# A change to a kernel

A Trainium2 kernel in raw Bass. Each change is traced through the code before it is run; then its result is given, and at the end why.

## The inputs

From the reference program:

~~~python
D_MODEL = 1024
BATCH = 1
SEQ = 512
DEPTH = 1
HEAD_DIM = 64
N_HEADS_NSA = 8
N_KV_NSA = 2
GROUP_NSA = N_HEADS_NSA // N_KV_NSA
N_HEADS_DIL = 8
ROPE_THETA = 500000.0
ROPE_DIM = HEAD_DIM // 4
CMP_BLOCK = 32
CMP_STRIDE = 16
CMP_HIDDEN = 256
SLC_BLOCK = 64
SLC_TOPK = 16
WIN_NSA = 512
DIL_CONFIGS = ((128, 1), (512, 4), (2048, 16))
BAND_BLOCK = 128
SLC_CHUNK = 64
N_EXPERTS = 32
TOP_K = 4
D_FF = D_MODEL
SWIGLU_LIMIT = 7.0
SWIGLU_ALPHA = 1.702
RMS_EPS = 1e-6
NEG_INF = -1e30
FORCE_SCORE = 1e9
Q_NSA = N_HEADS_NSA * HEAD_DIM
KV_NSA = N_KV_NSA * HEAD_DIM
Q_DIL = N_HEADS_DIL * HEAD_DIM
MIX_WIDTH = Q_NSA + Q_DIL
IN_WIDTHS = (Q_NSA, KV_NSA, KV_NSA, KV_NSA, KV_NSA, KV_NSA, KV_NSA, 3 * N_HEADS_NSA, Q_DIL, Q_DIL, Q_DIL)
IN_WIDTH = sum(IN_WIDTHS)
IN_SPLITS = tuple(int(s) for s in np.cumsum(IN_WIDTHS)[:-1])
SCALE = HEAD_DIM ** -0.5
kernel_name = "hybrid_nsa_dilated_moe_layer"
_drawn_inputs = setup_inputs
def setup_inputs(seed: int = 0) -> dict:
    key = jax.random.key(seed)
    ks = jax.random.split(key, 26)
    f32 = jnp.float32
    L = DEPTH
    def nrm(k, shape, scale):
        return jax.random.normal(k, shape, f32) * scale
    def gain(k, shape):
        return 1.0 + 0.05 * jax.random.normal(k, shape, f32)
    start = jax.random.randint(ks[2], (BATCH, 1), 0, 2048, jnp.int32)
    return {
        "x": nrm(ks[0], (BATCH, SEQ, D_MODEL), 1.0),
        "c": nrm(ks[1], (BATCH, D_MODEL), 1.0),
        "positions": start + jnp.arange(SEQ, dtype=jnp.int32)[None, :],
        "w_ada": nrm(ks[3], (L, D_MODEL, 6 * D_MODEL), D_MODEL ** -0.5),
        "b_ada": nrm(ks[4], (L, 6 * D_MODEL), 0.02),
        "g_pre_mix": gain(ks[5], (L, D_MODEL)),
        "g_post_mix": gain(ks[6], (L, D_MODEL)),
        "g_pre_ffn": gain(ks[7], (L, D_MODEL)),
        "g_post_ffn": gain(ks[8], (L, D_MODEL)),
        "w_in": nrm(ks[9], (L, D_MODEL, IN_WIDTH), D_MODEL ** -0.5),
        "cmp_pos": nrm(ks[10], (L, CMP_BLOCK, HEAD_DIM), 0.1),
        "w_cmp_k1": nrm(ks[11], (L, CMP_BLOCK * HEAD_DIM, CMP_HIDDEN), (CMP_BLOCK * HEAD_DIM) ** -0.5),
        "w_cmp_k2": nrm(ks[12], (L, CMP_HIDDEN, HEAD_DIM), CMP_HIDDEN ** -0.5),
        "w_cmp_v1": nrm(ks[13], (L, CMP_BLOCK * HEAD_DIM, CMP_HIDDEN), (CMP_BLOCK * HEAD_DIM) ** -0.5),
        "w_cmp_v2": nrm(ks[14], (L, CMP_HIDDEN, HEAD_DIM), CMP_HIDDEN ** -0.5),
        "g_out_nsa": gain(ks[15], (L, Q_NSA)),
        "g_out_dil": gain(ks[16], (L, Q_DIL)),
        "w_o": nrm(ks[17], (L, MIX_WIDTH, D_MODEL), MIX_WIDTH ** -0.5),
        "w_router": nrm(ks[18], (L, D_MODEL, N_EXPERTS), D_MODEL ** -0.5),
        "b_router": nrm(ks[19], (L, N_EXPERTS), 0.01),
        "w_up": nrm(ks[20], (L, N_EXPERTS, D_MODEL, 2 * D_FF), D_MODEL ** -0.5),
        "b_up": nrm(ks[21], (L, N_EXPERTS, 2 * D_FF), 0.02),
        "w_down": nrm(ks[22], (L, N_EXPERTS, D_FF, D_MODEL), D_FF ** -0.5),
        "b_down": nrm(ks[23], (L, N_EXPERTS, D_MODEL), 0.02),
    }
def setup_inputs(seed=0):
    import zlib
    import numpy as np
    out = dict(_drawn_inputs(seed))
    spreads = {}
    factors = {'b_up': 6.024, 'b_down': 8.0}
    for name, (base, spread) in spreads.items():
        noise = np.random.default_rng([zlib.crc32(name.encode()), seed]).standard_normal(out[name].shape)
        drawn = base * np.exp(spread * noise) if base else spread * noise
        out[name] = __import__('jax').numpy.asarray(drawn.astype(out[name].dtype))
    for name, factor in factors.items():
        out[name] = (out[name] * factor).astype(out[name].dtype)
    return out
~~~

## The kernel

This version passes the check below. Parts that the changes do not touch are left out, as marked.

~~~python
from contextlib import ExitStack
import numpy as np
import concourse.bass as bass
from concourse import mybir
ALU = mybir.AluOpType
ACT = mybir.ActivationFunctionType
AX = mybir.AxisListType
F32 = mybir.dt.float32
BF16 = mybir.dt.bfloat16
I32 = mybir.dt.int32
U32 = mybir.dt.uint32
P = 128
SEQ = 512
D = 1024
NT = SEQ // P
# ... lines 16 to 22 left out
SLOTS = 32
# ... lines 24 to 28 left out
MAX_CH = 104
N_CYC = 10
N_PART = 4 * N_CYC + 2
C_ID, C_QUART, C_SEL4, C_KEEP = 0, 128, 129, 130
C_TRI, C_MB, C_MULT, C_CM, C_CV, C_US, C_INVF = 130, 258, 770, 1282, 1410, 1538, 1666
C_PCOL, C_TOK, C_KEYC, C_THIRD, C_ORD, C_SPLIT, C_KEYR, C_I96, C_LESS, C_ALL = 1675, 1676, 1677, 1678, 1679, 1680, 1681, 1713, 1818, 1820
# ... lines 35 to 44 left out
def shape_constants():
# ... lines 46 to 52 left out
        mult = (dist >= 0) * ((dist <= 128).astype(int) + (dist % 4 == 0) + (dist % 16 == 0))
# ... lines 54 to 65 left out
    t[:, C_TOK] = 4 * (P - p)
# ... lines 67 to 69 left out
    t[:, C_I96:C_I96 + MAX_CH + 1] = np.arange(MAX_CH + 1)[None]
# ... lines 71 to 73 left out
    quarter = p // SLOTS
    t[:, C_QUART] = 4 * SEQ + quarter
    return t
def hybrid_layer(nc, a, out):
# ... lines 78 to 85 left out
    xn2_d = nc.dram_tensor("xn2_rows", (4 * SEQ, D // 4), F32).ap()
    x2_d = nc.dram_tensor("x2_rows", (SEQ, D), F32).ap()
    acc_d = nc.dram_tensor("token_sums", (SEQ, D), F32).ap()
# ... lines 89 to 92 left out
    with ExitStack() as ctx:
        W_ALL = 53200
        arena = ctx.enter_context(nc.sbuf_tensor("arena", [P, W_ALL], F32))
        ps = ctx.enter_context(nc.psum_tensor("ps", [P, 8, 512], F32))
        def sem(name):
            return ctx.enter_context(nc.semaphore(name))
        def take(at, *shape, parts=P, dt=F32):
            n = int(np.prod(shape))
            v = arena[0:parts, at:at + (n if dt in (F32, I32, U32) else n // 2)]
            if dt != F32:
                v = v.bitcast(dt)
            if len(shape) > 1:
                names = "abcd"[:len(shape)]
                v = v.rearrange(f"p ({' '.join(names)}) -> p {' '.join(names)}",
                                **{k: s for k, s in zip(names[1:], shape[1:])})
            return v
        def bc(ap, axis, n):
            v = ap.unsqueeze(axis)
            shape = list(v.shape)
            shape[axis] = n
            return v.broadcast_to(shape)
# ... lines 114 to 121 left out
        qraw, qrot, qdil, kdil = [take(16384 + 2048 * n, 4, SEQ) for n in range(4)]
        kslc, kwin = take(24576, 2, SEQ), take(25600, 2, SEQ)
        kc = take(26624, 4, SEQ)
        blk = take(30720, 16, 4, 32)
        hT = take(32768, KT, SEQ)
# ... lines 127 to 130 left out
        osq = take(4096, KT, SEQ)
        probs = take(26624, 4, 2, SEQ)
# ... lines 133 to 139 left out
        cur = [KEEP_AT]
        def put(*shape, parts=P, dt=F32):
            n = int(np.prod(shape))
            v = take(cur[0], *shape, parts=parts, dt=dt)
            cur[0] += n if dt in (F32, I32, U32) else (n + 1) // 2
            return v
        ck = put(C_KEEP)
        ident = ck[:, C_ID:C_ID + P]
        bsel = put(3, 4, SLOTS, dt=BF16)
        ab2 = put(16)
        ctab = put(3 * N_PART + 1, parts=1, dt=I32)
        fin = put(20)
# ... lines 152 to 158 stand in the diff
        sw_g, sw_s, act = put(2, P), put(2, P), put(2, P)
        actT = put(2, 4, SLOTS)
        repl = act.rearrange("p y n -> p (y n)").bitcast(BF16).rearrange("p (i n) -> p i n", n=P)
        in_chunk = take(cur[0], 16, MAX_CH, dt=BF16)
        row_all = take(cur[0] + 8 * MAX_CH, MAX_CH, parts=SLOTS, dt=I32)
        ybuf = put(D)[SLOTS:2 * SLOTS, :]
        gate_all = put(MAX_CH)
# ... lines 166 to 172 stand in the diff
        kcT, vc4 = put(2, 2, 32), put(2, HD)
        sc8 = put(3, 4, 8)
        zero = put(512)
        assert cur[0] <= W_ALL - 1, cur[0]
        cur[0] = PRE_AT
        trib, cm_b, mb_b = put(P, dt=BF16), put(P, dt=BF16), put(512, dt=BF16)
        V_AT = cur[0]
        v_slc, v_win = put(NT, P), put(NT, P)
        negm, lsum, scl = put(96), put(96), put(4, 4)
        sg = put(NT, 24)
        vt, modc, posT, vp = put(88), put(48), put(16), put(3, KT)
        ab1 = put(16)
        posi, posf = put(NT, dt=I32), put(NT)
        ang, trig, rk = put(NT, 8), put(2, NT, 8), put(2, NT, 8)
        brow = put(32)
        st, orstd = put(6, 8), put(8)
        wr, ones_f = put(KT, 32), put(P)
        ROUTE_AT = PRE_AT + TILE
        CF_AT = ROUTE_AT - (C_PCOL - C_KEEP)
        assert cur[0] <= CF_AT, cur[0]
        cf = take(CF_AT, C_ALL - C_KEEP)
        cur[0] = CF_AT + C_ALL - C_KEEP
        def const(at, n):
# ... lines 196 to 201 stand in the diff
        yrow = [take(CF_AT, D), take(V_AT, D)]
        ygain = take(MOE_AT + 256, D)
        assert cur[0] <= KEEP_AT, cur[0]
        pT = pbuf.rearrange("p (s h) k -> p s h k", h=2)
        gbm = ptb[:, 0:2, :].rearrange("p a b -> p (a b)")
        vr = pbuf[0:88, 0, 0:P]
        cposr = pbuf[0:16, 1, 0:P]
        mrow = pbuf[:, 2:4, :]
        rope_t = ptb[:, 0:2, :].rearrange("p a (b c) -> p (a b) c", c=256)
        mod_row = ptb[0:1, 2, :]
        silu_c = ptb[:, 2, 0:KT * 32].rearrange("p (j n) -> p j n", n=32)
        diag = pbuf[:, 0, :].rearrange("p (a b) -> p a b", b=P)
        lg = take(R_AT, NT, 32)
        top8, idx8 = take(R_AT + 128, NT, 8), take(R_AT + 160, NT, 8, dt=U32)
        eidx = take(R_AT + 192, NT, TOP_K)
        onehot = take(R_AT + 256, 16, 32)
        maskb = take(R_AT + 768, NT, 32, dt=BF16)
        key_r, key_c, n_c, less, more, start_c = [take(R_AT + 864 + n, *w, parts=32) for n, w in
                                                  ((0, (32,)), (32, (1,)), (33, (1,)), (34, (1,)), (35, (1,)), (36, (2,)))]
        above, at_rank, later, later2, next1 = [take(R_AT + 902 + 16 * n, 32, parts=32, dt=BF16) for n in range(5)]
        at_pos = [take(R_AT + 982 + 21 * n, N_PART, parts=32, dt=BF16) for n in range(2)]
        before_pos = [take(R_AT + 1024 + 22 * n, N_PART + 2, parts=32, dt=BF16) for n in range(2)]
        n_b = [take(R_AT + 1068 + 64 * n, P, parts=32, dt=BF16) for n in range(2)]
        xgT_words, turned_words = [v.rearrange("p k s -> p (k s)") for v in (xgT, turned)]
        flat_e, over = [xgT_words[:, P * n:P * (n + 1)].rearrange("p (i e) -> p i e", e=32) for n in range(2)]
        off, jump, first_n = [turned_words[:, 32 * n:32 * (n + 1)] for n in range(3)]
        prod = take(R_AT + 1280, 16, 32)
# ... lines 229 to 236 stand in the diff
        result, squared = take(FIN_AT + 2 * TILE, NT, D), take(FIN_AT + 3 * TILE, D)
        x2fin, gbf_fin = take(FIN_AT + 4 * TILE, NT, D), take(FIN_AT + 5 * TILE, D)
        RING = [(("ada", 0), 0), (("ada", 2), 2), (("in", 0), 1), (("ada", 1), 0), (("ada", 3), 2), (("ada", 4), 0),
                (("in", 1), 2), (("ada", 5), 0), (("ada", 6), 1), (("in", 2), 0), (("ada", 7), 1), (("in", 3), 2),
                (("ada", 8), 1), (("ada", 9), 0), (("ada", 10), 1), (("ada", 11), 0), (("in", 4), 1), (("c1", 0), 2),
                (("in", 5), 0), (("wo", 0), 0), (("wo", 1), 1)]
        ADA_AT = {m: n for n, m in enumerate((0, 2, 1, 3, 4, 5, 6, 7, 8, 9, 10, 11))}
        at_ring = {item: n for n, (item, slot) in enumerate(RING)}
        IN_COLS = [(0, 512), (512, 1024), (1024, 1304), (1304, 1816), (1816, 2328), (2328, 2840)]
        def ring_view(n):
            (kind, m), slot = RING[n]
            v = ring[slot]
# ... lines 249 to 257 left out
        def width(u):
            return P * sum(i + 1 for i, _ in units[u][2])
        def span(i, at):
            return slice(P * at, P * (at + i + 1))
        def stat(u, i):
            ty, pr, _ = units[u]
# ... lines 264 to 275 left out
        bconst, repl_ready, bias_split, bias_out = [sem(n) for n in ("bconst", "repl_ready", "bias_split", "bias_out")]
# ... lines 277 to 287 left out
            sem(n) for n in ("sc_ps", "sc_in", "sc_exp", "pc_ready", "pc_tr", "pc_sb")]
        qk_done, neg_ready, exp_done, scl_ready, scaled_act, scaled_pool = [
            sem(n) for n in ("qk_done", "neg_ready", "exp_done", "scl_ready", "scaled_act", "scaled_pool")]
        tr_done, pt_dve, pt_act, pv_done, o_ev, o_sq = [
            sem(n) for n in ("tr_done", "pt_dve", "pt_act", "pv_done", "o_ev", "o_sq")]
        sq_added, osum_ps, orstd_ready, y_nsa, y_sum, yg_ready = [
            sem(n) for n in ("sq_added", "osum_ps", "orstd_ready", "y_nsa", "y_sum", "yg_ready")]
        diag_ready, diag_ps, wo_ps, x2_ready, x2_out, xn2_out, logit_ps, mask_ready, count_ps, ctab_ready = [
            sem(n) for n in ("diag_ready", "diag_ps", "wo_ps", "x2_ready", "x2_out", "xn2_out", "logit_ps",
                             "mask_ready", "count_ps", "ctab_ready")]
        gx_in, gx_out = sem("gx_in"), sem("gx_out")
        tile_in = [[sem(f"tile_in{par}{n}") for n in range(6)] for par in range(2)]
        tile_used = [sem(f"tile_used{n}") for n in range(6)]
# ... lines 301 to 308 stand in the diff
        glu_ready, sig_ready, act_ready, y_ready, turn = [
            sem(n) for n in ("glu_ready", "sig_ready", "act_ready", "y_ready", "pool_turn")]
        actT_ready = [sem("actT_ready0"), sem("actT_ready1")]
        written, gate_ready, gate_ps, gate_sb, row_idx_moved, rows_zero, filled = [
            sem(n) for n in ("written", "gate_ready", "gate_ps", "gate_sb", "row_idx_moved", "rows_zero", "filled")]
        FILLED = 16
        up_ps = [sem("up_ps0"), sem("up_ps1")]
        fin_in = [sem(f"fin_in{i}") for i in range(NT)]
        out_done, tail_chain = sem("out_done"), sem("tail_chain")
        fin_dve = sem("fin_dve")
        PJ = {n: NT * n for n in range(6)}
        def pj_bank(t):
            return 4 + t if t < NT else t % 2
        GROUPS = [("qraw", j) for j in range(4)] + [("qrot", j) for j in range(4)] + \
                 [("dup", j) for j in range(6)] + [("kwin", j) for j in range(2)] + \
                 [("qdil", j) for j in range(4)] + [("kdil", j) for j in range(4)]
        at_group = {g: n for n, g in enumerate(GROUPS)}
        NORM_X, NORM_O = range(2)
        SQ_X, SQ_ALL = 4, 4 + 3 * NT
        def y_norm(i):
            return 3 + 2 * i, SQ_X + 3 * i + 2
        def h_norm(i):
            return 4 + 2 * i, SQ_X + 3 * i + 3
        NORM_ALL = 2 + 2 * NT
# ... lines 333 to 339 stand in the diff
        block = ctx.enter_context(nc.Block())
        @block.sync
        def _(sp):
            sp.dma_start(cvec[:, :], c_d.rearrange("a (p j) -> (a p) j", j=KT)).then_inc(c_in, 16)
            for i in range(NT):
                sp.dma_start(xs[:, i, :], x_d[i * P:(i + 1) * P, :]).then_inc(x_in, 16)
            sp.dma_start(ck, consts[:, 0:C_KEEP]).then_inc(consts_in, 16)
            vecs = [("b_ada", 48), ("g_pre_mix", 8), ("g_post_mix", 8), ("g_pre_ffn", 8), ("g_post_ffn", 8),
                    ("g_out_nsa", 4), ("g_out_dil", 4)]
            row = 0
            for name, n in vecs:
                sp.dma_start(vr[row:row + n, :], a[name].rearrange("l (r q) -> (l r) q", q=P)).then_inc(vec_in, 16)
# ... lines 352 to 357 left out
            def load_rows():
# ... lines 359 to 362 left out
                sp.dma_start(brow[:, :], a["b_router"].broadcast_to([P, 32])).then_inc(wr_in, 16)
# ... lines 364 to 406 left out
            sp.wait_ge(bconst, BCONST)
            fill = halves.rearrange("(r p) n -> p r n", p=P)
            for half in range(2):
                sp.dma_start(fill[:, 4 * half:4 * half + 4], bc(zero, 1, 4)).then_inc(filled, 16)
# ... lines 411 to 432 left out
                return sp.value_load(ctab[0:1, bass.ds(q + table, 1)] if not isinstance(q, int)
                                     else ctab[0:1, q + table:q + table + 1], min_val=lo, max_val=hi)
            sp.wait_ge(bias_out, 96)
            sp.wait_ge(bconst, BCONST)
            load_bias(2, 1)
            load_bias(0, 0)
            sp.wait_ge(tile_tr, TILE_2 + 2 * NT)
            sp.wait_ge(x2_out, 16 * NT)
            load_tile(3, 0, 0)
            sp.wait_ge(logit_ps, NT + 1)
            load_tile(2, 0, 0)
            sp.wait_ge(xn2_out, 16 * NT)
# ... lines 445 to 451 stand in the diff
                used = of_place(FIRST, done, 1, MAX_CH)
                if par:
                    load_bias(slot, e)
                for n in range(6):
                    sp.wait_ge(tile_used[n], used)
                    if not par and n == 4:
                        load_bias(slot, e)
                    load_tile(n, par, e)
            with sp.Fori(0, N_CYC) as cyc:
                load_expert(cyc * 4 + 2, cyc * 4 + 1, 1, 1)
                load_expert(cyc * 4 + 4, cyc * 4 + 3, 1, 3)
                load_expert(cyc * 4 + 5, cyc * 4 + 4, 0, 0)
            sp.wait_ge(gbf_out, 16)
            total = of_place(FIRST, N_PART, N_PART, MAX_CH - 3)
            sp.wait_ge(tile_used[5], of_place(FIRST, N_PART - 1, N_PART - 1, MAX_CH - 4))
            sp.dma_start(gbf_fin, gbf_d).then_inc(x2_back, 16)
            sp.dma_start(x2fin, x2_d.rearrange("(i p) n -> p i n", p=P)).then_inc(x2_back, 16)
            sp.wait_ge(written, total * 16 + FILLED)
# ... lines 470 to 477 left out
        def _(pool):
# ... lines 479 to 481 left out
            pool.memset(onesb, 1.0).then_inc(bconst, 1)
            pool.memset(ones_f, 1.0).then_inc(bconst, 1)
            pool.memset(biasw, 0.0).then_inc(bconst, 1)
            pool.memset(zero, 0.0).then_inc(bconst, 1)
# ... lines 486 to 494 left out
            for part in range(3):
                up_rows = bass.AP(bias_d.tensor, bias_d.offset + part * 256,
                                  [[36 * 256, N_EXP], [6 * 256, 4], [3 * 256, 2], [1, 256]])
                down_rows = bass.AP(bias_d.tensor, bias_d.offset + (24 + part) * 256,
                                    [[36 * 256, N_EXP], [3 * 256, 4], [1, 256]])
                pool.dma_start(up_rows, bias_b[:, part, 0:512]).then_inc(bias_out, 16)
                pool.dma_start(down_rows, bias_b[:, part, 512:768]).then_inc(bias_out, 16)
            pool.wait_ge(pos_in, 32)
            pool.wait_ge(consts_in, 16)
            pool.tensor_copy(identb, ident).then_inc(bconst, 1)
            for dst, at, n in ((trib, C_TRI, P), (usb, C_US, P), (mb_b, C_MB, 512), (cm_b, C_CM, P),
                               (expb[:, 0:1], C_PCOL, 1)):
# ... lines 507 to 512 stand in the diff
            pool.memset(blk[:, :, :, 31:32], 0.0).then_inc(blk_zero, 1)
            def add_squares(pr):
                if pr % 4:
                    dst = osq[:, pr // 4 * 4, :]
                    pool.wait_ge(o_sq, pr + 1)
                    pool.tensor_tensor(dst, dst, osq[:, pr, :], ALU.add).then_inc(sq_added, 1)
                    pool.wait_ge(sq_added, pr - pr // 4)
            for u, (ty, pr, rows) in enumerate(units):
                pool.wait_ge(scl_ready, u + 1)
                for n, (i, at) in enumerate(rows):
                    pb = probs[:, u % 4, 1, span(i, at)]
                    ins = pool.tensor_scalar(pb, pb, scl[:, u % 4, 2 * n + 1:2 * n + 2], None, ALU.mult)
# ... lines 525 to 530 left out
            for i in range(NT):
                pool.tensor_scalar(repl[0:32, i].rearrange("p (g s) -> p g s", g=4), bc(ident[0:32, 0:32], 1, 4),
                                   4.0 * P * (NT - i) if i else 1.0, None, ALU.mult).then_inc(repl_ready, 1)
            pool.memset(xg_in, 0.0).then_inc(rows_zero, 1)
            pool.tensor_copy(idxs, const(C_PCOL, 1)[0:SLOTS]).then_inc(row_idx_moved, 1)
            pool.wait_ge(rows_zero, 1)
            pool.wait_ge(row_idx_moved, 1)
            def scatter(sums, rows):
                pool.indirect_dma_start(sums, bass.IndirectOffsetOnAxis(idxs, 0), rows, None,
                                        bounds_check=SEQ - 1, oob_is_err=False, compute_op=ALU.add).then_inc(written, 16)
            pool.wait_ge(filled, 32)
            scatter(halves, zero[0:SLOTS, :])
            pool.wait_ge(xn2_out, 16 * NT)
# ... lines 544 to 552 stand in the diff
                gather(gidx_all[:, c:c + 1])
            pool.wait_ge(ctab_ready, 1)
            total = pool.value_load(ctab[0:1, FIRST + N_PART:FIRST + N_PART + 1], min_val=N_PART, max_val=MAX_CH - 3)
            def add_rows(c):
                pool.wait_ge(written, c * 16 + FILLED)
                pool.sem_inc(turn, 1)
                pool.tensor_copy(idxs, row_all[:, bass.ds(c, 1)]).then_inc(row_idx_moved, 1)
                pool.wait_ge(row_idx_moved, c + 2)
                pool.sem_inc(turn, 1)
# ... lines 562 to 568 stand in the diff
                pool.tensor_copy(idxg, gidx_all[:, bass.ds(c + 3, 1)]).then_inc(idx_moved, 1)
                pool.wait_ge(idx_moved, c + 1)
                pool.wait_ge(xg_turned, c + 3)
                pool.sem_inc(turn, 1)
                gather(idxg)
                add_rows(c)
        @block.scalar
        def _(act_e):
            def root(norm):
                act_e.wait_ge(ms_ready, norm + 1)
                act_e.activation(st[:, 2, :], st[:, 1, :], ACT.Sqrt).then_inc(root_ready, 1)
                if norm == NORM_O:
                    act_e.wait_ge(orstd_ready, 1)
# ... lines 582 to 636 left out
            def gelu(i):
                if i == 2:
# ... lines 639 to 641 left out
                    act_e.activation(gel_e, gel_t, ACT.Exp, scale=-2.0 * float(np.sqrt(2.0 / np.pi)))\
# ... lines 643 to 724 left out
            act_e.activation(actT[:, 0, 0, 0:16], ab2, ACT.Sigmoid).then_inc(y_ready, 1)
            act_e.wait_ge(ctab_ready, 1)
            total = act_e.value_load(ctab[0:1, FIRST + N_PART:FIRST + N_PART + 1], min_val=1, max_val=MAX_CH - 3)
            act_e.wait_ge(gate_ps, 1)
            for g in range(4):
                ins = act_e.activation(gate_all[SLOTS * g:SLOTS * (g + 1)], ps[0:32, 6, 0:MAX_CH], ACT.Copy)
            ins.then_inc(gate_sb, 1)
            act_e.wait_ge(gate_sb, 1)
            with act_e.Fori(0, total) as c:
# ... lines 734 to 737 left out
                act_e.wait_ge(written, c * 16 + FILLED)
                act_e.sem_inc(act_turn, 1)
                for g in range(4):
                    rows = slice(SLOTS * g, SLOTS * (g + 1))
                    ins = act_e.activation(ybuf[:, 256 * g:256 * (g + 1)], ps[rows, 5, 0:256], ACT.Copy,
                                           scale=gate_all[rows, bass.ds(c, 1)])
                ins.then_inc(y_ready, 1)
# ... lines 745 to 758 left out
        def _(v):
            links = [0]
            def link(ins):
                links[0] += 1
                ins.then_inc(chain, 1)
                v.wait_ge(chain, links[0])
# ... lines 765 to 793 left out
            v.tensor_copy(silu_c, bc(c_act, 2, 32)).then_inc(silu_ready, 1)
# ... lines 795 to 841 left out
            link(v.tensor_tensor(ang, bc(posf, 2, 8), bc(const(C_INVF, 8), 1, NT), ALU.mult))
# ... lines 843 to 858 left out
            def rope(view, n, heads_n):
                x1, x2 = view[:, :, :, 0:8], view[:, :, :, 8:16]
                cos, sin = bc(trig[:, 1], 2, heads_n), bc(trig[:, 0], 2, heads_n)
# ... lines 862 to 869 left out
            def group_evac(g):
# ... lines 871 to 876 left out
                elif kind == "dup" and j < 4:
# ... lines 878 to 880 left out
                    v.tensor_copy(kc[HD:P, j, 0:SEQ - 1], b[HD:P, 1:SEQ]).then_inc(tg_ev, 1)
# ... lines 882 to 886 left out
            def gain_diag(m, half, n):
                if n:
                    v.wait_ge(diag_ps, n)
                for q in range(4):
                    kt = 4 * half + q
                    col = (16, 40)[m] + kt
                    ins = v.tensor_scalar(diag[:, q, :], ident, modc[:, col:col + 1], None, ALU.mult)
# ... lines 894 to 920 left out
            for q in range(4):
                src = bass.AP(kc.tensor, kc.offset + q * SEQ, [[kc.ap[0][0], P], [2, 16], [16, 31]])
                ins = v.tensor_tensor(blk[:, :, q, 0:31], src, bc(posT, 2, 31), ALU.add)
# ... lines 924 to 955 left out
            for g in range(2):
                src = bc(hps[:, :, 64 + 32 * g:96 + 32 * g], 2, 4)
# ... lines 958 to 973 left out
            v.tensor_tensor(p_view, s_view, bc(m32, 2, 32), ALU.add).then_inc(sc_in, 1)
# ... lines 975 to 982 left out
            def sums(u):
# ... lines 984 to 987 left out
                if ty == N_DIL:
                    for i, at in rows:
                        for h in range(2):
                            pb, n = probs[:, u % 4, h, span(i, at)], stat(u, i) + h
                            ins = v.tensor_tensor_reduce(pb, pb, const(C_MULT + (3 - i) * P, (i + 1) * P), 1.0, 0.0,
# ... lines 993 to 1017 left out
            def compressed_probs():
# ... lines 1019 to 1022 left out
                link(v.tensor_tensor(p_view, p_view, bc(g32, 2, 32), ALU.mult))
                valid = const(C_CV, P).rearrange("p (i c) -> p i c", c=32)
                p4 = p_cmp.rearrange("p i (h c) -> p i h c", c=32)
                v.tensor_tensor(p4, p4, bc(valid, 2, 8), ALU.mult).then_inc(pc_ready, 1)
# ... lines 1027 to 1057 left out
            v.tensor_tensor(wr, wr, bc(ab2[:, 0:8], 2, 32), ALU.mult).then_inc(order_sb, 1)
# ... lines 1059 to 1063 left out
            def route(i):
# ... lines 1065 to 1069 left out
                ins = v.tensor_tensor(gk[:, i, :], top8[:, i, 0:TOP_K], top8[:, i, 0:1].broadcast_to([P, TOP_K]),
# ... lines 1071 to 1075 left out
                link(v.tensor_tensor(mine, bc(const(C_I96, 32), 1, TOP_K), bc(eidx[:, i, :], 2, 32), ALU.is_equal))
                with nc.allow_low_precision("sums of zeros and ones are exact"):
                    v.tensor_reduce(maskb[:, i, :], mine.rearrange("p k e -> p e k"), AX.X, ALU.add)\
                        .then_inc(mask_ready, 1)
            oh4 = onehot.rearrange("p (i k) e -> p i k e", k=TOP_K)
            for i in range(NT):
# ... lines 1082 to 1090 left out
                                    gbm[:, 512 * n:512 * (n + 1)], ALU.mult).then_inc(yg_ready, 1)
                rstd_of(y_norm(i), (st[:, 0, i:i + 1], st[:, 0, 4 + i:5 + i]), i)
                v.wait_ge(yg_ready, 2 * (i + 1))
                v.scalar_tensor_tensor(out=xs[:, i, :], in0=ygain, scalar=st[:, 3, i:i + 1],
                                       in1=xs[:, i, :], op0=ALU.mult, op1=ALU.add).then_inc(x2_ready, 1)
                if i:
                    route(i - 1)
                v.wait_ge(tile_tr, TILE_2 + 2 * i + 1)
                v.tensor_copy(hT[:, 0:4, i * P:(i + 1) * P], ps[:, 4, :].rearrange("p (k q) -> p k q", q=P))\
                    .then_inc(ev_dve, 1)
                rstd_of(h_norm(i), (st[:, 5, i:i + 1],), 4 + i)
                v.wait_ge(x2_ready, i + 1)
# ... lines 1103 to 1108 stand in the diff
            link(v.scalar_tensor_tensor(out=key_c, in0=each, scalar=32.0, in1=const(C_KEYC, 1)[0:32],
                                        op0=ALU.mult, op1=ALU.add))
            v.tensor_scalar(above, key_r, key_c, None, ALU.is_lt).then_inc(order_sb, 1)
            link(v.tensor_scalar(n_c, each, 1.0 / SLOTS, (SLOTS - 1.0) / SLOTS - 0.5 + 0.5 / SLOTS,
                                 ALU.mult, ALU.add))
            link(v.tensor_scalar(n_c, n_c, MAGIC, None, ALU.add))
# ... lines 1115 to 1120 stand in the diff
            link(v.tensor_scalar(more, less, -1.0, 1.0, ALU.mult, ALU.max))
            v.wait_ge(order_ps, POS)
            link(v.tensor_copy(start_c, ps[0:32, 7, 64:66]))
            at, split = start_c[:, 0:1], start_c[:, 1:2]
            v.tensor_scalar(n_b[0], less.broadcast_to([32, P]), split, n_c, ALU.mult, ALU.add)
            v.tensor_scalar(n_b[1], more.broadcast_to([32, P]), split, None, ALU.mult)
            starts = ps[0:32, 7, 32:64]
            v.tensor_scalar(later, starts, at, None, ALU.is_gt)
            v.tensor_scalar(later2, starts, at, 2.0, ALU.subtract, ALU.is_gt)
            v.tensor_scalar(next1, starts, at, -1.0, ALU.subtract, ALU.is_equal).then_inc(order_sb, 1)
            for n in range(2):
                v.tensor_scalar(at_pos[n], const(C_I96, N_PART)[0:32], at, 2.0 * n, ALU.subtract, ALU.is_equal)
                ins = v.tensor_scalar(before_pos[n][:, 0:N_PART + 1], const(C_I96, N_PART + 1)[0:32], at, 2.0 * n,
# ... lines 1134 to 1140 stand in the diff
            v.tensor_tensor(flat_e, in_expert, bc(off, 1, NT), ALU.add)
            link(v.tensor_tensor(over, in_expert, bc(first_n, 1, NT), ALU.is_ge))
            link(v.tensor_tensor(over, over, bc(jump, 1, NT), ALU.mult))
            link(v.tensor_tensor(flat_e, flat_e, over, ALU.add))
            link(v.tensor_tensor(prod.rearrange("p (i k) e -> p i k e", k=TOP_K), oh4, bc(flat_e, 2, TOP_K), ALU.mult))
            link(v.tensor_reduce(flatk, prod, AX.X, ALU.add))
            link(v.tensor_scalar(chunk_of, flatk, 1.0 / SLOTS, 0.5 / SLOTS - 0.5, ALU.mult, ALU.add))
            link(v.tensor_scalar(chunk_of, chunk_of, MAGIC, MAGIC, ALU.add, ALU.subtract))
            link(v.scalar_tensor_tensor(out=slot_of, in0=chunk_of, scalar=-float(SLOTS), in1=flatk, op0=ALU.mult,
                                        op1=ALU.add))
            v.tensor_tensor(in_slot, bc(const(C_I96, SLOTS), 1, 16), bc(slot_of, 2, SLOTS), ALU.is_equal)
            chunks = const(C_I96, MAX_CH)
            v.wait_ge(written, FILLED)
            v.tensor_tensor(in_chunk[:, 0:12], bc(chunks, 1, 12), bc(chunk_of[:, 0:12], 2, MAX_CH), ALU.is_equal)\
                .then_inc(pick_ready, 1)
            link(v.tensor_tensor(in_chunk[:, 12:16], bc(chunks, 1, 4), bc(chunk_of[:, 12:16], 2, MAX_CH), ALU.is_equal))
            v.wait_ge(pick_ready, 1)
            v.tensor_scalar(tok_chunk, in_chunk, const(C_TOK, 1), None, ALU.mult).then_inc(pick_ready, 1)
            v.wait_ge(gx_out, 1)
            link(v.tensor_reduce(gsum, gk, AX.X, ALU.add))
            link(v.reciprocal(gsum, gsum))
            link(v.tensor_tensor(gk, gk, bc(gsum, 2, TOP_K), ALU.mult))
            gates = gk.rearrange("p i k -> p (i k)")
            link(v.tensor_copy(gate_bits[:, 0], gates))
            link(v.tensor_tensor(gate_left, gates, gate_bits[:, 0], ALU.subtract))
            link(v.tensor_copy(gate_bits[:, 1], gate_left))
            link(v.tensor_tensor(gate_bits[:, 2], gate_left, gate_bits[:, 1], ALU.subtract))
# ... lines 1168 to 1181 stand in the diff
            def spread(step):
                step(v.tensor_tensor(turned, turned, bc(ab2[:, 0:8], 2, SLOTS), ALU.mult))
            def shift_rows():
                v.tensor_tensor(xgT, turned, bc(ab2[:, 8:16], 2, SLOTS), ALU.add).then_inc(xgT_ready, 1)
            v.wait_ge(gathered, 16)
            turn_rows(link)
# ... lines 1188 to 1193 stand in the diff
            PER = 5
            with v.Fori(0, total) as c:
                n_in = [0]
                base = v.snap(c * PER + BASE)
                def step(ins):
                    n_in[0] += 1
                    ins.then_inc(chain, 1)
                    v.wait_ge(chain, base + n_in[0])
                def glu(y):
                    up = ps[:, y, 0:256].rearrange("p (n two) -> p n two", two=2)
                    v.wait_ge(up_ps[y], c + 1)
                    v.tensor_scalar(sw_g[:, y], up[:, :, 0], LIMIT, None, ALU.min).then_inc(glu_ready, 1)
# ... lines 1206 to 1262 left out
        def _(pe):
            pe.wait_ge(consts_in, 16)
            pe.wait_ge(vec_in, 16 * 8)
            pe.transpose(ps[:, 7, 0:88], vr, ident[0:88, 0:88])
            pe.transpose(ps[:, 7, 128:144], cposr, ident[0:16, 0:16]).then_inc(vt_ps, 1)
# ... lines 1268 to 1281 left out
            def ada_t(n):
                row = mrow[:, ADA_AT[n] % 2, :]
                pe.wait_ge(row_sb, ADA_AT[n] + 1)
                total = ck[:, C_SEL4:C_SEL4 + 1] if n < PE_ADA else ones_f[:, 0:1]
# ... lines 1286 to 1294 left out
            def turn_tiles(part):
                for kt in part:
                    if kt >= 6:
                        pe.wait_ge((ev_dve, ev_act)[kt % 2], 3)
                    for i in range(NT):
                        if kt == 0:
                            pe.wait_ge(xn_ready, i + 1)
                        ins = pe.transpose(ps[:, TURN_BANK[kt], i * P:(i + 1) * P], xn[:, i, kt * P:(kt + 1) * P], ident)
# ... lines 1303 to 1352 left out
            def turn_group(g):
# ... lines 1354 to 1356 left out
                for i in range(NT):
# ... lines 1358 to 1362 left out
                    ins = pe.transpose(ps[:, 4 + g % 4, i * P:(i + 1) * P], src, ident)
# ... lines 1364 to 1385 left out
            def hidden_turned():
                pe.wait_ge(hid_ready, 1)
                pe.wait_ge(gb_sb, 2)
                for j in range(2):
                    ins = pe.transpose(ps[:, 2, j * P:(j + 1) * P], gel_u[:, j * P:(j + 1) * P], ident)
# ... lines 1391 to 1404 left out
            pe.wait_ge(bconst, ONES)
# ... lines 1406 to 1419 left out
            def compressed_scores():
                pe.wait_ge(cv_sb, 1)
                pe.wait_ge(bconst, BCONST)
                pe.wait_ge(tg_ev, at_group[("qdil", 3)] + 1)
                for i in range(NT):
                    rhs = bc(cm_b[:, 32 * i:32 * (i + 1)], 1, 8)
# ... lines 1426 to 1471 left out
            def turn(u):
# ... lines 1473 to 1476 left out
                for h in range(2):
                    for kb in range(width(u) // P):
                        cols = slice(kb * P, (kb + 1) * P)
                        ins = pe.transpose(ps[:, 4 + h, cols], probs[:, u % 4, h, cols], ident)
                ins.then_inc(tr_done, 1)
            def turn_compressed(g):
# ... lines 1483 to 1485 left out
                for i in range(NT):
                    ins = pe.transpose(ps[:, 7, i * P:(i + 1) * P], p_cmp[:, i, g * P:(g + 1) * P], ident)
# ... lines 1488 to 1537 left out
            for kt in range(KT):
                ins = pe.matmul(ps[:, 4, 0:32], ab2[:, 8 + kt:9 + kt].broadcast_to([P, P]), wr[:, kt, :],
                                start=(kt == 0), stop=(kt == KT - 1))
            ins.then_inc(logit_ps, 1)
            def turn_x2(i):
# ... lines 1543 to 1546 left out
                else:
                    pe.wait_ge(order_sb, SCALED)
                for half in range(2):
                    for k in range(4):
                        ins = pe.transpose(ps[:, 4 + half, k * P:(k + 1) * P], xs[:, i, 4 * half + k:D:KT], ident)
# ... lines 1552 to 1559 left out
            def keep_warm(n):
                for _ in range(n):
# ... lines 1562 to 1580 left out
            pe.wait_ge(y_nsa, 2 * NT - 1)
            keep_warm(5)
            turn_x2(NT - 1)
            keep_warm(2)
            logits(NT - 1)
            keep_warm(4)
            pe.wait_ge(mask_ready, NT)
            for i in range(NT):
                for j in range(i + 1):
                    pe.matmul(ps[:, 5, 32 * i:32 * (i + 1)], usb if j == i else onesb, maskb[:, j, :],
                              start=(j == 0), stop=(j == i))
            for i in range(NT):
                pe.matmul(ps[:, 6, 0:32], onesb, maskb[:, i, :], start=(i == 0), stop=(i == NT - 1))
# ... lines 1594 to 1599 stand in the diff
            pe.matmul(ps[0:32, 7, 64:66], at_rank, ordb[0:32, 31:33], start=True, stop=True)
            pe.matmul(ps[0:32, 7, 32:64], ordb[0:32, 0:32], at_rank, start=True, stop=True).then_inc(order_ps, 1)
            pe.wait_ge(order_sb, LATER)
            pe.matmul(ps[:, 7, 96:128], n_b[0], later, start=True, stop=False)
            pe.matmul(ps[:, 7, 96:128], n_b[1], later2, start=False, stop=True)
            pe.matmul(ps[:, 7, 128:160], n_b[0], next1, start=True, stop=True)
            pe.matmul(ps[:, 7, 160:192], n_b[0], identb[0:32, 0:32], start=True, stop=True).then_inc(order_ps, 1)
            pe.wait_ge(order_sb, TABLES)
            pe.matmul(ps[0:1, 4, ORD:ORD + N_PART], expb[0:32, 0:1], at_pos[0], start=True, stop=True)
            for n in range(2):
                pe.matmul(ps[0:1, 4, NCH:NCH + N_PART], n_b[n][:, 0:1], at_pos[n], start=(n == 0), stop=(n == 1))
            for n in range(2):
                ins = pe.matmul(ps[0:1, 4, FIRST:FIRST + N_PART + 1], n_b[n][:, 0:1], before_pos[n][:, 0:N_PART + 1],
                                start=(n == 0), stop=(n == 1))
            ins.then_inc(order_ps, 1)
            keep_warm(8)
            pe.wait_ge(pick_ready, 1)
            for i in range(1, NT):
                for k in range(TOP_K):
                    n = TOP_K * (i - 1) + k
                    pe.matmul(ps[0:32, 3, MAX_CH * i:MAX_CH * (i + 1)], in_slot[:, n, :], in_chunk[:, n, :],
                              start=(k == 0), stop=(k == TOP_K - 1))
            pe.wait_ge(pick_ready, 2)
            for n in range(16):
                ins = pe.matmul(ps[0:32, 3, 0:MAX_CH], in_slot[:, n, :], tok_chunk[:, n, :], start=(n == 0), stop=(n == 15))
            ins.then_inc(pick_ps, 1)
            keep_warm(1)
            pe.wait_ge(picked_sb, 1)
            pe.wait_ge(repl_ready, NT)
            for i in range(NT):
                ins = pe.matmul(ps[:, 2, 0:MAX_CH], repl[0:32, i, :], picked[:, i, :], start=(i == 0),
                                stop=(i == NT - 1))
            ins.then_inc(spread_ps, 1)
            for m in range(3):
                pe.wait_ge(gate_ready, m + 1)
                for n in range(16):
# ... lines 1636 to 1643 stand in the diff
                def of_part(table, lo, hi):
                    at = ctab[0:1, q + table:q + table + 1] if isinstance(q, int) else ctab[0:1, bass.ds(q + table, 1)]
                    return pe.value_load(at, min_val=lo, max_val=hi)
                chunks = of_part(NCH, 1, 16)
                first = of_part(FIRST, 0, MAX_CH)
                with pe.Fori(0, chunks) as j:
                    c = first + j
                    def out_of(bank, g):
                        return ps[SLOTS * g:SLOTS * (g + 1), bank, 0:256]
                    pe.wait_ge(xgT_ready, c + 1)
                    for y, n in UP_ORDER:
                        if y == 0:
                            pe.wait_ge(tile_in[par][n], loads)
                        for k in range(2):
                            for g in range(4):
                                at = y * D + 256 * g
                                ins = pe.matmul(out_of(y, g), xgT[:, 2 * n + k, :],
# ... lines 1661 to 1670 left out
                    pe.wait_ge(y_ready, c + 1)
# ... lines 1672 to 1693 left out
def kernel(**inputs):
# ... lines 1695 to 1702 left out
    out = nc.dram_tensor("out_y", (SEQ, D), F32, kind="ExternalOutput").ap()
    hybrid_layer(nc, args, out)
    r = _run(nc, [arrays], core_ids=[0])
    return np.asarray(r.results[0]["out_y"]).reshape(1, SEQ, D)
~~~

## The check

Each version is built for the chip and then run in the instruction-level simulator with its race detector on. The run must end, and the outputs must be finite and agree with the reference within bounds. A version can fail by a data race, a semaphore race, a deadlock, NaN or inf, wrong values, a read of memory that it has not written, or a refusal by the build. The simulator fills memory that was never written with NaN and refuses most reads of bytes that still belong to an earlier tile. The race detector takes semaphore waits and drains, with what follows from them, as order. Queue order serves between TensorE's matmuls and transposes, except in the row-tile case below; on another engine it does not order a compute instruction's write after an earlier compute instruction's read, whatever the distance. It also counts as data races, when nothing orders them, two engines on one PSUM bank and 32-partition quadrant, reads included; two matmuls from different row tiles of one tiling mode into one bank and quadrant; and two Pool instructions in which different Q7 cores both read or both write the same 16 partitions, the cores being counted from each operand's start partition. A wait on an engine's compute instruction covers its earlier compute instructions. Most reads of SBUF or PSUM bytes last written under another tensor's name are refused, padding included.

## Change 1, to the kernel above

~~~diff
--- before.py
+++ after.py
@@ -152,7 +152,7 @@
         c_act = fin[:, 0:KT]
         biasw = put(4, D // 4, dt=BF16)
         gidx_all, gk = put(MAX_CH, dt=I32), put(NT, TOP_K)
-        idxg, idxs = put(1, dt=I32), put(1, parts=SLOTS, dt=I32)
+        idxg, idxs, idxf = put(1, dt=I32), put(1, parts=SLOTS, dt=I32), put(1, dt=I32)
         MOE_AT = cur[0]
         xg_in, turned = put(256), put(KT, SLOTS)
         xgT = put(KT, SLOTS)
@@ -166,7 +166,7 @@
         in_slot = sw_g.rearrange("p y n -> p (y n)").bitcast(BF16).rearrange("p (n s) -> p n s", s=SLOTS)
         in_slot_gate = [v.bitcast(BF16).rearrange("p (n s) -> p n s", s=SLOTS) for v in
                         (sw_s.rearrange("p y n -> p (y n)"), actT.rearrange("p y k s -> p (y k s)"),
-                         xgT.rearrange("p k s -> p (k s)"))]
+                         act.rearrange("p y n -> p (y n)"))]
         assert cur[0] <= W_ALL, cur[0]
         cur[0] = MOE_AT
         v_dil = put(NT, 512)
@@ -196,6 +196,8 @@
             return cf[:, at - C_KEEP:at - C_KEEP + n]
         identb, usb, onesb = [put(P, dt=BF16) for _ in range(3)]
         ordb, expb = put(34, dt=BF16), put(2, dt=BF16)
+        tokb = put(NT, 2, dt=BF16)
+        first_at, first_slot = put(NT), put(NT, SLOTS, dt=BF16)
         R_AT = cur[0]
         pbuf = put(4, 512)
         ptb = put(3, 512)
@@ -229,8 +231,8 @@
         flatk, chunk_of, slot_of = [take(R_AT + 1792 + 16 * n, 16) for n in range(3)]
         gsum = take(R_AT + 1848, NT)
         tok_chunk = take(R_AT + 2320, 16, MAX_CH, dt=BF16)
-        gate_bits = turned_words[:, 96:120].bitcast(BF16).rearrange("p (m n) -> p m n", n=16)
-        gate_left = turned_words[:, 128:144]
+        gate_bits = take(R_AT + 2064, 24).bitcast(BF16).rearrange("p (m n) -> p m n", n=16)
+        gate_left = take(R_AT + 2096, 16)
         picked = take(R_AT + 1856, NT, MAX_CH, parts=32, dt=BF16)
         FIN_AT = 0 * TILE
         acc_in, gained_y = take(FIN_AT, NT, D), take(FIN_AT + TILE, NT, D)
@@ -301,8 +303,8 @@
         gbf_out, x2_back, idx_moved, act_turn, picked_sb, spread_ps = [
             sem(n) for n in ("gbf_out", "x2_back", "idx_moved", "act_turn", "picked_sb", "spread_ps")]
         order_sb, order_ps = [sem(n) for n in ("order_sb", "order_ps")]
-        SCALED, ABOVE, AT_RANK, LATER, TABLES = 1, 2, 3, 4, 5
-        RANK, POS, OFF, LISTS = 1, 2, 3, 4
+        SCALED, FIRST_IN, ABOVE, AT_RANK, LATER, TABLES = 1, 2, 3, 4, 5, 6
+        FIRST_OUT, RANK, POS, OFF, LISTS = 1, 2, 3, 4, 5
         biasw_in = [sem(f"biasw_in{n}") for n in range(4)]
         pick_ready, pick_ps, idx_ready, gathered, xg_turned, xgT_ready = [
             sem(n) for n in ("pick_ready", "pick_ps", "idx_ready", "gathered", "xg_turned", "xgT_ready")]
@@ -333,7 +335,7 @@
         ORD, NCH, FIRST = 0, N_PART, 2 * N_PART
         UP_ORDER = [(0, 0), (1, 0), (0, 1), (1, 1), (0, 2), (0, 3), (1, 2), (1, 3)]
         TILE_H, TILE_2 = 0, 8
-        BCONST, ONES = 13, 2
+        BCONST, ONES = 18, 2
         GAIN_BANK = [2, 2, 6, 6]
         TURN_BANK = [4, 5, 6, 7, 0, 1, 0, 1]
         PE_ADA = 4
@@ -445,7 +447,7 @@
             sp.wait_ge(mask_ready, NT)
             load_tile(4, 0, 0)
             sp.wait_ge(ctab_ready, 1)
-            sp.wait_ge(idx_ready, 1)
+            sp.wait_ge(idx_ready, 2)
             load_tile(5, 0, 0)
             def load_expert(q, done, par, slot):
                 e = of_place(ORD, q, 0, N_EXP - 1)
@@ -507,6 +509,10 @@
                 pool.tensor_copy(dst, const(at, n)).then_inc(bconst, 1)
             pool.tensor_copy(ordb[:, 0:32], const(C_ORD, 1).broadcast_to([P, 32])).then_inc(bconst, 1)
             pool.tensor_copy(ordb[:, 32:33], const(C_SPLIT, 1)).then_inc(bconst, 1)
+            pool.tensor_scalar(tokb[:, :, 0], const(C_TOK, 1).broadcast_to([P, NT]), -1.0, None, ALU.mult)\
+                .then_inc(bconst, 1)
+            for i in range(NT):
+                pool.memset(tokb[:, i, 1:2], -4.0 * P * (NT - 1 - i)).then_inc(bconst, 1)
             pool.tensor_scalar(bsel.rearrange("p y g s -> p (y g) s"), bc(const(C_I96, 12), 2, SLOTS),
                                const(C_THIRD, 1), None, ALU.is_equal).then_inc(bconst, 1)
             pool.wait_ge(bias_out, 96)
@@ -544,9 +550,10 @@
             def gather(rows):
                 pool.indirect_dma_start(xg_in, None, xn2_d, bass.IndirectOffsetOnAxis(rows, 0),
                                          bounds_check=4 * SEQ - 1, oob_is_err=False).then_inc(gathered, 16)
+            pool.wait_ge(written, FILLED)
             pool.wait_ge(idx_ready, 1)
-            pool.wait_ge(written, FILLED)
-            gather(gidx_all[:, 0:1])
+            gather(idxf)
+            pool.wait_ge(idx_ready, 2)
             for c in (1, 2):
                 pool.wait_ge(gathered, 16 * c)
                 pool.wait_ge(xg_turned, c)
@@ -562,7 +569,7 @@
                 pool.wait_ge(y_ready, c + 2)
                 pool.sem_inc(turn, 1)
                 scatter(acc_d, ybuf)
-            pool.wait_ge(idx_ready, 2)
+            pool.wait_ge(idx_ready, 3)
             with pool.Fori(0, total) as c:
                 pool.wait_ge(gathered, c * 16 + 48)
                 pool.sem_inc(turn, 1)
@@ -1103,6 +1110,11 @@
                 v.tensor_scalar(yrow[i % 2], xs[:, i, :], st[:, 3, 4 + i:5 + i], None, ALU.mult).then_inc(xn_ready, 1)
             route(NT - 1)
             v.wait_ge(count_ps, 1)
+            in_expert = ps[:, 5, 0:P].rearrange("p (i e) -> p i e", e=32)
+            link(v.scalar_tensor_tensor(out=first_at, in0=maskb[:, :, 1], scalar=float(2 * SEQ), in1=in_expert[:, :, 1],
+                                        op0=ALU.mult, op1=ALU.add))
+            v.scalar_tensor_tensor(out=first_slot, in0=bc(const(C_I96, SLOTS), 1, NT), scalar=float(2 * SEQ),
+                                   in1=bc(first_at, 2, SLOTS), op0=ALU.add, op1=ALU.is_equal).then_inc(order_sb, 1)
             each = ps[0:32, 6, 32:33]
             v.scalar_tensor_tensor(out=key_r, in0=ps[0:32, 6, 0:32], scalar=32.0, in1=const(C_KEYR, 32)[0:32],
                                    op0=ALU.mult, op1=ALU.add)
@@ -1115,6 +1127,9 @@
             v.wait_ge(order_ps, RANK)
             v.tensor_scalar(at_rank, ps[0:32, 7, 0:32], const(C_PCOL, 1)[0:32], None, ALU.is_equal)\
                 .then_inc(order_sb, 1)
+            v.wait_ge(order_ps, FIRST_OUT)
+            v.tensor_scalar(idxf, ps[:, 1, 0:1], ck[:, C_QUART:C_QUART + 1], ps[:, 1, 1:2], ALU.add, ALU.add)\
+                .then_inc(idx_ready, 1)
             link(v.tensor_scalar(n_c, n_c, MAGIC, 1.0, ALU.subtract, ALU.max))
             link(v.tensor_scalar(less, n_c, const(C_LESS, 1)[0:32], const(C_LESS + 1, 1)[0:32], ALU.mult, ALU.add))
             link(v.tensor_scalar(less, less, MAGIC, MAGIC, ALU.add, ALU.subtract))
@@ -1134,7 +1149,6 @@
                                       ALU.subtract, ALU.is_gt)
             ins.then_inc(order_sb, 1)
             v.wait_ge(order_ps, OFF)
-            in_expert = ps[:, 5, 0:P].rearrange("p (i e) -> p i e", e=32)
             link(v.tensor_scalar(turned_words[:, 0:96], ps[:, 7, 96:192], float(SLOTS), None, ALU.mult))
             v.wait_ge(order_ps, LISTS)
             v.tensor_copy(ctab, ps[0:1, 4, 0:3 * N_PART + 1]).then_inc(ctab_ready, 1)
@@ -1168,14 +1182,15 @@
             v.wait_ge(pick_ps, 1)
             v.tensor_copy(picked, ps[0:32, 3, 0:NT * MAX_CH].rearrange("p (i c) -> p i c", c=MAX_CH))\
                 .then_inc(picked_sb, 1)
+            def gate_slots(m):
+                v.tensor_tensor(in_slot_gate[m], in_slot, bc(gate_bits[:, m], 2, SLOTS), ALU.mult).then_inc(gate_ready, 1)
+            v.wait_ge(y_ready, 1)
+            gate_slots(0)
+            gate_slots(1)
             v.wait_ge(spread_ps, 1)
             v.tensor_scalar(gidx_all, ps[:, 2, 0:MAX_CH], -1.0, ck[:, C_QUART:C_QUART + 1], ALU.mult, ALU.add)\
                 .then_inc(idx_ready, 1)
-            v.tensor_scalar(row_all, ps[0:SLOTS, 2, 0:MAX_CH], -0.25, float(SEQ), ALU.mult, ALU.add).then_inc(idx_ready, 1)
-            v.wait_ge(y_ready, 1)
-            for m in range(3):
-                v.tensor_tensor(in_slot_gate[m], in_slot, bc(gate_bits[:, m], 2, SLOTS), ALU.mult).then_inc(gate_ready, 1)
-            v.wait_ge(gate_ps, 1)
+            gate_slots(2)
             def turn_rows(step):
                 rows = xg_in.rearrange("p (r j) -> p j r", j=KT)
                 v.transpose(turned, rows).then_inc(xg_turned, 1)
@@ -1188,6 +1203,8 @@
             v.wait_ge(xg_turned, 1)
             spread(link)
             shift_rows()
+            v.tensor_scalar(row_all, ps[0:SLOTS, 2, 0:MAX_CH], -0.25, float(SEQ), ALU.mult, ALU.add).then_inc(idx_ready, 1)
+            v.wait_ge(gate_ps, 1)
             v.wait_ge(ctab_ready, 1)
             total = v.value_load(ctab[0:1, FIRST + N_PART:FIRST + N_PART + 1], min_val=1, max_val=MAX_CH - 3)
             BASE = links[0]
@@ -1594,6 +1611,12 @@
             for i in range(NT):
                 ins = pe.matmul(ps[0:32, 6, 32:33], maskb[:, i, :], onesb[:, 0:1], start=(i == 0), stop=(i == NT - 1))
             ins.then_inc(count_ps, 1)
+            pe.wait_ge(order_sb, FIRST_IN)
+            for i in range(NT):
+                for g in range(4):
+                    ins = pe.matmul(ps[SLOTS * g:SLOTS * (g + 1), 1, 0:2], first_slot[:, i, :], tokb[:, i, :],
+                                    start=(i == 0), stop=(i == NT - 1))
+            ins.then_inc(order_ps, 1)
             pe.wait_ge(order_sb, ABOVE)
             pe.matmul(ps[0:32, 7, 0:32], onesb[0:32, 0:32], above, start=True, stop=True).then_inc(order_ps, 1)
             pe.wait_ge(order_sb, AT_RANK)
@@ -1636,8 +1659,6 @@
                     ins = pe.matmul(ps[0:32, 6, 0:MAX_CH], in_slot_gate[m][:, n, :], in_chunk[:, n, :],
                                     start=(m == 0 and n == 0), stop=(m == 2 and n == 15))
             ins.then_inc(gate_ps, 1)
-            for _ in range(16):
-                pe.matmul(ps[:, 0, 0:P], ident, ident, start=True, stop=True)
             pe.wait_ge(idx_ready, 1)
             pe.wait_ge(ctab_ready, 1)
             def part(q, par, slot, loads, bias_loads):
~~~

### Trace

1. Hunks in order.
 - `idxf` added in the kept area.
 - `in_slot_gate[2]` moves from `xgT` to `act`.
 - `tokb`, `first_at`, `first_slot` added before `R_AT`.
 - `gate_bits` and `gate_left` move from `turned_words` to `R_AT + 2064` and `R_AT + 2096`.
 - `order_sb` and `order_ps` gain a step each; `BCONST` goes 13 to 18.
 - SP waits `idx_ready` 2 before `load_tile(5, 0, 0)`.
 - Pool fills `tokb`, gathers first with `idxf`, and then waits for `idx_ready` 2 and 3.
 - DVE builds `first_slot` and `idxf`; the gate products are split around `gidx_all`; `row_all` and the `gate_ps` wait move after the first `shift_rows()`.
 - PE adds 16 matmuls into bank 1 and drops 16 warm matmuls on bank 0.

2. `bconst`: one `tensor_scalar` and four memsets each increment once, so 13 + 5 = 18. These Pool writes touch different bytes. `ONES` stays 2, since the first memsets are unmoved. The count closes.

3. Semaphore steps. `order_sb` now receives SCALED 1, `first_slot` 2, `above` 3, `at_rank` 4, `later` 5, tables 6. `order_ps` receives the new matmuls 1, rank 2, positions 3, offsets 4, lists 5. The increments stand in that order on DVE and on PE, and every wait uses the names. DVE waits RANK before FIRST_OUT, and FIRST_OUT is already met by then. No cycle: PE needs 2 from DVE, which needs only `count_ps`.

4. Values of `idxf`. `first_at` is 1024 * mask + rank within expert 1, and `first_slot` is 1 where that equals slot + 1024. Token p = 5 of tile 2 gives `tokb` values 4*5 - 512 = -492 and -512. Their sum is -1004; adding 2048 + quarter gives 1044 + quarter, which is 4 * 261 + quarter. An empty slot gives 2048 + quarter, above the bound 2047, and is skipped. The factors are exact in bf16. Is expert 1 the right one for chunk 0? `load_expert(cyc * 4 + 2, cyc * 4 + 1, 1, 1)` reuses par 1 after part 0, and the prologue has `load_bias(2, 1)` beside expert 0's par 0 tiles, so expert 1 is part 0. The values close.

5. Operands. `first_at` has one PSUM tensor input. `idxf` takes one PSUM tensor and two fp32 pointer scalars, one of them in PSUM; the Trainium skill's PSUM page says that pointer scalars do not count in the limit of one PSUM input. `first_at` is linked before its reader. `maskb` is covered through `count_ps`, which follows PE's `mask_ready` wait.

6. Bank 1. The four `g` outputs lie in four quadrants, and each has its own `start` at i = 0, so none clears another. DVE reads bank 1 before it issues TABLES, which PE needs before the `keep_warm(8)` and later work. The expert loop follows PE's `idx_ready` 1, which is the `idxf` read itself. Bank 1 closes.

7. `act` as `in_slot_gate[2]`: `repl` shares these bytes and PE reads it for the spread matmuls. DVE waits `spread_ps` 1 before `gate_slots(2)`, so that WAR closes. `xgT` is now free for `shift_rows()` before the gate matmuls end.

8. Bank 2 and `row_all`: the read now follows the first `xgT_ready`. PE can then start the up matmuls, whose printed outputs are banks 0 and 1. The down matmuls on `actT` need DVE's activation, which follows `row_all` in DVE order. Pool waits `idx_ready` 3 before its loop reads `row_all`. The lines of the down product are left out; nothing printed conflicts.

9. Space before `R_AT`: `tokb` 4 words, `first_at` 4, `first_slot` 64, together 72. `CF_AT` is placed so that `C_PCOL` sits at `ROUTE_AT`; 145 constant words remain, then 192 + 18 + 72, so `R_AT = ROUTE_AT + 427`. `pbuf` and `ptb` add 3584 and end at `ROUTE_AT + 4011`. One expert's weights are 24576 words per partition in six tiles, thus 4096 each, and 4011 fits in the tile. In bytes that leaves 340. The kept area grows by one word for `idxf`; its bound `cur[0] <= W_ALL` cannot be summed from the printed lines.

10. New home of `gate_bits`: `picked` covers `R_AT + 1856` to `R_AT + 2064`, so the 24 words at 2064 to 2088 do not meet it; `gate_left` at 2096 to 2112 stays below `tok_chunk` at 2320. In tile terms, `gate_bits` lies at `ROUTE_AT + 2491` to `ROUTE_AT + 2515`, inside the 4096 words of the tile from `ROUTE_AT`.

11. Which load writes that tile? Tile 4 is loaded after `mask_ready` NT, when DVE still reads `const(C_I96, ...)` and `const(C_PCOL, 1)` and writes `tok_chunk` beyond `ROUTE_AT`; it cannot be that one. The load held for `ctab_ready` and for the index is `load_tile(5, 0, 0)`, which fits: the last readers of the routing area were finished when `gidx_all` was written. The placement line is left out, but these waits and the 12 * 4096 words of tiles fix it.

12. Does any read of that tile follow the released wait? DVE issues `gate_slots(0)`, `gate_slots(1)`, waits `spread_ps`, writes `gidx_all` with `.then_inc(idx_ready, 1)`, the second increment, then issues `gate_slots(2)`, which reads `bc(gate_bits[:, 2], 2, SLOTS)`. SP passes `sp.wait_ge(idx_ready, 2)` on that increment and starts the DMA into the tile. `gate_bits[:, 2]` is words 16 to 24 of the 24, at `ROUTE_AT + 2507` to `+ 2515`.

13. Is there another wait that holds the DMA? `ctab_ready` was met long before. `gate_ready` 3 is waited for by PE alone. The DMA does not depend on `gate_slots(2)`. The wait on `idx_ready` 2 covers DVE work up to `gidx_all`, not the next instruction. Before the change `gate_bits` lay in `turned_words`, outside every tile, so late reads were harmless. The DMA write and the DVE read are unordered.

14. Weighing: index values, counts, banks and space hold. The one fault is the move of `gate_bits` into the area that tile 5 overwrites, with the third product read after the increment that releases the load. DMA latency might let the bytes survive in time, but a detector that takes only waits and drains, with what follows from them, as order sees a write and a read with nothing between them. A data race on SBUF is forecast.

Verdict before the run: it fails with a data race (chance of passing: 10 in 100).

### Result

The version failed with a data race.

~~~text
RaceCondition: Single-core race (core 0)
WRITE(arena) without proper synchronization with prior op READ(arena) which is DVE instruction #610, but this WRITE is only synchronized with DVE instructions through #609. The current op is SDMA packets on HWDGE queue of SP (qSPDynamicHW) engines 0,1,2,3,4,5,6,7,8,9,10,11,12,13,14,15 (#70 on engine 0).
Prior Instruction I-2459 : DVE TensorTensor out=[dt.bfloat16@arena_set+103104:[[106400, 128], [1, 512]]] in=[dt.bfloat16@arena_set+102080:[[106400, 128], [1, 512]], dt.bfloat16@arena_set+95126:[[106400, 128], [1, 16], [0, 32]]] op=AluOpType.mult  update:S[gate_ready]++1
Current Instruction I-167 :  SP DMACopy wait:S[idx_ready]>=2 out=[dt.float32@arena_set+45056:[[53200, 128], [1, 4096]]] in=[dt.float32@in_w_down_set+524288:[[4096, 128], [1, 4096]]] queue=qSPDynamicHW mode=Copy oob_is_err=True cce_op=AluOpType.bypass single_packet=False ant_dge_precooked=True  update:S[tile_in05]+=16
~~~

## Trying a fix

Step 12 found it: DVE #610 is `gate_slots(2)`, reading bf16 element 95126, word 47563, inside the DMA's words 45056 to 49152. `idx_ready` 2 covers only #609. SP needs an increment from the third product; `gate_ready` 3 supplies it without delaying `gidx_all`.

~~~diff
--- before.py
+++ after.py
@@ -448,5 +448,5 @@
             load_tile(4, 0, 0)
             sp.wait_ge(ctab_ready, 1)
-            sp.wait_ge(idx_ready, 2)
+            sp.wait_ge(gate_ready, 3)
             load_tile(5, 0, 0)
             def load_expert(q, done, par, slot):
~~~

`gate_ready` is incremented by DVE alone, three times, and the third follows `gidx_all`, so the new wait covers everything the old one did and the last read of `gate_bits`. The third product needs `y_ready` 1 and `spread_ps` 1, neither of which needs tile 5 by the printed lines, so no cycle appears. No space changes. The remaining risk is a later fault hidden so far, such as the late bank 2 read for `row_all` against left-out matmuls. Chance of passing: 84 in 100.

The patched version passed the check.

The pass confirms that waiting for the third product is enough order for the load; it was run in the simulator, not on a chip. The patch cures the fault, because the load now starts after the last read of `gate_bits`. It gives up the overlap of SP's tile 5 load with `gate_slots(2)`. The late bank 2 read for `row_all` raised no objection.

## Why change 1 failed

The deciding rule, in the message, is that a wait on a compute instruction covers that instruction and the earlier compute instructions of its engine, not the next one. In the original kernel `gate_bits` lay in `turned_words`, which tile 5 does not overwrite, so the order of the products and the index increments did not matter to the load.

A chip has the same hazard: the Trainium skill's architecture page calls unsynchronised access to the same memory a real hazard. Weight bytes could replace the third part of the split gates, `gate_bits[:, 2]`. First-byte latency of about 0.6 µs may hide it; this was not run.

The trace in hindsight. Steps 12 and 13 decided it: `gate_slots(2)` follows the increment that frees the load, and no other wait holds the DMA.

Step 11 is false where it says "the last readers of the routing area were finished when `gidx_all` was written". In the changed code `gate_slots(2)` still reads there, as step 12 then finds.

The message settles the placement that step 11 had to infer, its line being left out: tile 5 starts 11 * 4096 words into the arena. It also bears out the sum of 427 in step 9 and the start at 2507 in step 12. Step 8 on bank 2 and step 9 on the kept area rested partly on left-out lines. The patched version passed with both unchanged, so the check objects to neither.

To carry over. When a scratch buffer that compute instructions use moves into memory that a later DMA overwrites, list every access to it and check that the waits before the DMA cover the last one on each engine: they may count an increment of that instruction, of a later compute instruction on its engine, or of one that is itself ordered after it. This matters especially where the same change splits those reads around the increment.
